# Parking the convolution's inputs and outputs in DRAM, keeping the second half's residual in SBUF, and moving some seven-product sums to GpSimd

A Trainium2 kernel in Tile, reviewed for correctness before it was run.

## The reference

~~~python
import math
import jax, jax.numpy as jnp
from jax import lax
import numpy as np
D_MODEL = 1024
BATCH = 1
SEQ = 256
DEPTH = 2
DEC_BATCH = 1
DEC_SEQ = 1024
PAST_LEN = 128
N_MIXERS = 2
N_ATTN_LAYERS = (DEPTH + 1) // 2
N_CONV_LAYERS = DEPTH // 2
HEAD_DIM = 64
N_HEADS = D_MODEL // HEAD_DIM
N_KV_HEADS = 4
GROUP = N_HEADS // N_KV_HEADS
Q_DIM = N_HEADS * HEAD_DIM
KV_DIM = N_KV_HEADS * HEAD_DIM
QKV_DIM = Q_DIM + 2 * KV_DIM
Q_BLOCK = 128
GRID_W = 64
ROPE_AXIS_DIM = HEAD_DIM // 2
ROPE_THETA = 10000.0
CONV_WIDTH = 31
CONV_PAD = CONV_WIDTH // 2
FFN_DIM = ((8 * D_MODEL + 3 * 256 - 1) // (3 * 256)) * 256
RMS_EPS = 1e-6
LN_EPS = 1e-5
kernel_name = "hybrid_axial_gqa_conformer_encoder"
def _rms_norm(x, g):
    xf = x.astype(jnp.float32)
    y = xf * lax.rsqrt(jnp.mean(xf * xf, axis=-1, keepdims=True) + RMS_EPS)
    return (y * g.astype(jnp.float32)).astype(x.dtype)
def _layer_norm(x, g, b):
    xf = x.astype(jnp.float32)
    mu = jnp.mean(xf, axis=-1, keepdims=True)
    xc = xf - mu
    var = jnp.mean(xc * xc, axis=-1, keepdims=True)
    y = xc * lax.rsqrt(var + LN_EPS)
    return (y * g.astype(jnp.float32) + b.astype(jnp.float32)).astype(x.dtype)
def _axial_rope_tables(seq_len):
    rows = seq_len // GRID_W
    row_ids = jnp.repeat(jnp.arange(rows, dtype=jnp.float32), GRID_W)
    col_ids = jnp.tile(jnp.arange(GRID_W, dtype=jnp.float32), rows)
    inv_freq = ROPE_THETA ** (-jnp.arange(0, ROPE_AXIS_DIM, 2, dtype=jnp.float32) / ROPE_AXIS_DIM)
    ang_r = row_ids[:, None] * inv_freq[None, :]
    ang_c = col_ids[:, None] * inv_freq[None, :]
    return jnp.cos(ang_r), jnp.sin(ang_r), jnp.cos(ang_c), jnp.sin(ang_c)
def _rotate_half(x, cos, sin):
    f = x.shape[-1] // 2
    x1, x2 = x[..., :f], x[..., f:]
    c = cos[:, None, :]
    s = sin[:, None, :]
    return jnp.concatenate([x1 * c - x2 * s, x2 * c + x1 * s], axis=-1)
def _apply_axial_rope(x, tables):
    cos_r, sin_r, cos_c, sin_c = tables
    xf = x.astype(jnp.float32)
    xr = _rotate_half(xf[..., :ROPE_AXIS_DIM], cos_r, sin_r)
    xc = _rotate_half(xf[..., ROPE_AXIS_DIM:], cos_c, sin_c)
    return jnp.concatenate([xr, xc], axis=-1).astype(x.dtype)
def _attention(h, w_qkv, q_norm_g, k_norm_g, w_o):
    B, S, _ = h.shape
    qkv = h @ w_qkv
    q = qkv[..., :Q_DIM].reshape(B, S, N_HEADS, HEAD_DIM)
    k = qkv[..., Q_DIM:Q_DIM + KV_DIM].reshape(B, S, N_KV_HEADS, HEAD_DIM)
    v = qkv[..., Q_DIM + KV_DIM:].reshape(B, S, N_KV_HEADS, HEAD_DIM)
    tables = _axial_rope_tables(S)
    scale = 1.0 / math.sqrt(HEAD_DIM)
    q = _apply_axial_rope(_rms_norm(q, q_norm_g), tables) * jnp.asarray(scale, dtype=h.dtype)
    k = _apply_axial_rope(_rms_norm(k, k_norm_g), tables)
    n_blk = S // Q_BLOCK
    qb = q.reshape(B, n_blk, Q_BLOCK, N_KV_HEADS, GROUP, HEAD_DIM).transpose(1, 0, 2, 3, 4, 5)
    def one_block(q_blk):
        s = jnp.einsum('bqkgd,bskd->bkgqs', q_blk, k, preferred_element_type=jnp.float32)
        p = jax.nn.softmax(s, axis=-1).astype(v.dtype)
        return jnp.einsum('bkgqs,bskd->bqkgd', p, v)
    o = lax.map(one_block, qb)
    o = o.transpose(1, 0, 2, 3, 4, 5).reshape(B, S, Q_DIM)
    return o @ w_o
def _conformer_conv(h, w_in, b_in, dw_w, dw_b, ln_g, ln_b, w_out, b_out):
    C = h.shape[-1]
    u = h @ w_in + b_in
    a, gate = u[..., :C], u[..., C:]
    u = a * jax.nn.sigmoid(gate)
    u = lax.conv_general_dilated(
        u, dw_w[:, None, :], window_strides=(1,), padding=[(CONV_PAD, CONV_PAD)],
        dimension_numbers=('NWC', 'WIO', 'NWC'), feature_group_count=C) + dw_b
    u = jax.nn.silu(_layer_norm(u, ln_g, ln_b))
    return u @ w_out + b_out
def _swiglu(h, w_gate, w_up, w_down):
    return (jax.nn.silu(h @ w_gate) * (h @ w_up)) @ w_down
def _trunk(x, attn_norm_g, w_qkv, q_norm_g, k_norm_g, w_o,
           conv_norm_g, conv_w_in, conv_b_in, dw_w, dw_b, conv_ln_g, conv_ln_b, conv_w_out, conv_b_out,
           ffn_norm_g, w_gate, w_up, w_down, final_norm_g):
    for i in range(DEPTH):
        j = i // N_MIXERS
        if i % N_MIXERS == 0:
            x = x + _attention(_rms_norm(x, attn_norm_g[j]), w_qkv[j], q_norm_g[j], k_norm_g[j], w_o[j])
        else:
            x = x + _conformer_conv(_rms_norm(x, conv_norm_g[j]), conv_w_in[j], conv_b_in[j], dw_w[j], dw_b[j],
                                    conv_ln_g[j], conv_ln_b[j], conv_w_out[j], conv_b_out[j])
        x = x + _swiglu(_rms_norm(x, ffn_norm_g[i]), w_gate[i], w_up[i], w_down[i])
    return _rms_norm(x, final_norm_g)
def setup_inputs(seed: int = 0) -> dict:
    key = jax.random.key(seed)
    ks = jax.random.split(key, 24)
    f32 = jnp.float32
    def w(k, shape, fan_in):
        return jax.random.normal(k, shape, f32) * (fan_in ** -0.5)
    def gain(k, shape):
        return 1.0 + 0.02 * jax.random.normal(k, shape, f32)
    def bias(k, shape):
        return 0.02 * jax.random.normal(k, shape, f32)
    D, F, NA, NC = D_MODEL, FFN_DIM, N_ATTN_LAYERS, N_CONV_LAYERS
    return {
        "x_prompt": jax.random.normal(ks[0], (BATCH, SEQ, D), f32),
        "x_sample": jax.random.normal(ks[1], (DEC_BATCH, DEC_SEQ, D), f32),
        "attn_norm_g": gain(ks[2], (NA, D)),
        "w_qkv": w(ks[3], (NA, D, QKV_DIM), D),
        "q_norm_g": gain(ks[4], (NA, HEAD_DIM)),
        "k_norm_g": gain(ks[5], (NA, HEAD_DIM)),
        "w_o": w(ks[6], (NA, Q_DIM, D), Q_DIM),
        "conv_norm_g": gain(ks[7], (NC, D)),
        "conv_w_in": w(ks[8], (NC, D, 2 * D), D),
        "conv_b_in": bias(ks[9], (NC, 2 * D)),
        "dw_w": w(ks[10], (NC, CONV_WIDTH, D), CONV_WIDTH),
        "dw_b": bias(ks[11], (NC, D)),
        "conv_ln_g": gain(ks[12], (NC, D)),
        "conv_ln_b": bias(ks[13], (NC, D)),
        "conv_w_out": w(ks[14], (NC, D, D), D),
        "conv_b_out": bias(ks[15], (NC, D)),
        "ffn_norm_g": gain(ks[16], (DEPTH, D)),
        "w_gate": w(ks[17], (DEPTH, D, F), D),
        "w_up": w(ks[18], (DEPTH, D, F), D),
        "w_down": w(ks[19], (DEPTH, F, D), F),
        "final_norm_g": gain(ks[20], (D,)),
    }
def reference(x_prompt, x_sample, attn_norm_g, w_qkv, q_norm_g, k_norm_g, w_o,
              conv_norm_g, conv_w_in, conv_b_in, dw_w, dw_b, conv_ln_g, conv_ln_b, conv_w_out, conv_b_out,
              ffn_norm_g, w_gate, w_up, w_down, final_norm_g):
    y_prompt = _trunk(x_prompt, attn_norm_g, w_qkv, q_norm_g, k_norm_g, w_o,
                      conv_norm_g, conv_w_in, conv_b_in, dw_w, dw_b, conv_ln_g, conv_ln_b, conv_w_out, conv_b_out,
                      ffn_norm_g, w_gate, w_up, w_down, final_norm_g)
    y_sample = _trunk(x_sample, attn_norm_g, w_qkv, q_norm_g, k_norm_g, w_o,
                      conv_norm_g, conv_w_in, conv_b_in, dw_w, dw_b, conv_ln_g, conv_ln_b, conv_w_out, conv_b_out,
                      ffn_norm_g, w_gate, w_up, w_down, final_norm_g)
    return (y_prompt, y_sample)
_first_inputs = setup_inputs
def setup_inputs(seed=0):
    import zlib
    import numpy as np
    out = dict(_first_inputs(seed))
    spreads = {}
    factors = {'attn_norm_g': 8.0,
     'q_norm_g': 8.0,
     'k_norm_g': 8.0,
     'conv_norm_g': 29.365,
     'conv_b_in': 28.198,
     'dw_b': 23.344,
     'conv_ln_g': 36.487,
     'conv_ln_b': 35.28,
     'conv_b_out': 26.228,
     'ffn_norm_g': 2.845,
     'final_norm_g': 8.729}
    for name, (base, spread) in spreads.items():
        noise = np.random.default_rng([zlib.crc32(name.encode()), seed]).standard_normal(out[name].shape)
        drawn = base * np.exp(spread * noise) if base else spread * noise
        out[name] = __import__('jax').numpy.asarray(drawn.astype(out[name].dtype))
    for name, factor in factors.items():
        out[name] = (out[name] * factor).astype(out[name].dtype)
    return out
_narrow_inputs = setup_inputs
def setup_inputs(seed=0):
    out = dict(_narrow_inputs(seed))
    wider = {'conv_ln_g': 3.42, 'conv_ln_b': 3.35, 'conv_b_out': 3.33, 'final_norm_g': 3.33}
    for name, times in wider.items():
        mean = out[name].mean()
        out[name] = (mean + times * (out[name] - mean)).astype(out[name].dtype)
    return out
_drawn_inputs = setup_inputs
def setup_inputs(seed=0):
    import zlib
    import numpy as np
    out = dict(_drawn_inputs(seed))
    spreads = {}
    factors = {}
    for name, (base, spread) in spreads.items():
        noise = np.random.default_rng([zlib.crc32(name.encode()), seed]).standard_normal(out[name].shape)
        drawn = base * np.exp(spread * noise) if base else spread * noise
        out[name] = __import__('jax').numpy.asarray(drawn.astype(out[name].dtype))
    for name, factor in factors.items():
        out[name] = (out[name] * factor).astype(out[name].dtype)
    return out
~~~

## The kernel before

This version passed the check below.

Parts that the change does not touch are left out, as marked.

~~~python
from contextlib import ExitStack
import numpy as np
import concourse.bass as bass
import concourse.tile as tile
from concourse import mybir
from concourse.masks import make_identity
from concourse._compat import with_exitstack
F32 = mybir.dt.float32
F32R = mybir.dt.float32r
I32 = mybir.dt.int32
AF = mybir.ActivationFunctionType
ALU = mybir.AluOpType
AX = mybir.AxisListType
PSUM = bass.MemoryType.PSUM
DRAM = bass.MemoryType.DRAM
P = 128
D = 1024
NK = D // P
SP, SS = 256, 1024
T = SP + SS
NT = T // P
HD = 64
FF = 2816
CW = 31
PAD = CW // 2
RMS_EPS = 1e-6
LN_EPS = 1e-5
SLOT = 688
(R_CONV, R_F0, R_F1, R_DWB, R_LNG, R_LNB, R_BOUT, R_BA, R_BG, R_DW) = range(10)
NROW = R_DW + CW
class Half:
    def __init__(self, lo, hi):
        self.lo, self.hi = lo, hi
        self.len = hi - lo
        self.n = self.len // 2
        self.per = next(k for k in (3, 4) if self.n % k == 0 and self.n // k <= P)
        self.w = self.n // self.per
        self.nst = 2 * self.per
HA, HB = Half(0, 640), Half(640, 1280)
CA, CB = Half(0, 624), Half(624, 1280)
GAP = PAD + 1
WEIGHTS, RAW, THIRDS = 5, 4, 2
FOLLOW = 2
LAG = 7
AHEAD = 2
SLOTS, SQUARES, LOADS = 48, 3, 3
RATE, RATE0 = 5, 4
WAIT = 12
PE_ACT = {mybir.EngineType.PE, mybir.EngineType.Activation}
PE_DVE = {mybir.EngineType.PE, mybir.EngineType.DVE}
@with_exitstack
def trunk(ctx: ExitStack, tc: tile.TileContext, a: dict):
    nc = tc.nc
    V, S, PE, GP = nc.vector, nc.scalar, nc.tensor, nc.gpsimd
    dram = ctx.enter_context(tc.tile_pool(name="dram", bufs=1, space=DRAM))
    q_d = [dram.tile([T, D], F32, name=f"q_d{i}") for i in range(2)]
    o_d = dram.tile([D, T], F32, name="o_d")
    x_d = dram.tile([D, T], F32, name="x_d")
    w7_d = {(m, f): dram.tile([P, 7, D], F32, name=f"w7_{m}_{f}") for m in ("w_gate", "w_up") for f in range(0, FF // P, 2)}
    const = ctx.enter_context(tc.tile_pool(name="const", bufs=1))
    small = ctx.enter_context(tc.tile_pool(name="small", bufs=4))
    wp = ctx.enter_context(tc.tile_pool(name="wp", bufs=1))
    ident = const.tile([P, P], F32, name="ident")
    make_identity(nc, ident)
    ident_r = const.tile([P, P], F32R, name="ident_r")
    V.tensor_copy(out=ident_r, in_=ident)
    mean_m = const.tile([P, P], F32, name="mean_m")
    GP.memset(mean_m, 1.0 / D)
    ones = const.tile([P, 1], F32, name="ones")
    GP.memset(ones, 1.0)
    cols = const.tile([P, NK, NROW], F32, name="cols")
    def col(ct, r):
        return cols[:, ct, r:r + 1]
    def rsqrt(*args):
# ... lines 75 to 77 left out
    def rsqrt_steps(v, shape, scale, eps):
        rows = shape[0]
        w = small.tile([P, 8], F32, name="rs_w")[:rows, :shape[1]]
        V.tensor_scalar(out=w, in0=v, scalar1=scale, scalar2=eps, op0=ALU.mult, op1=ALU.add)
        r = small.tile([P, 8], F32, name="rs_r", bufs=5)[:rows, :shape[1]]
        yield r
        for _ in newton(w, r, *(small.tile([P, 8], dt, name=f"rs_{n}")[:rows, :shape[1]]
# ... lines 85 to 87 left out
    def newton(w, r, yi, y0, t):
        V.tensor_scalar(out=yi, in0=w.bitcast(I32), scalar1=1, scalar2=None, op0=ALU.logical_shift_right)
        yield
        V.tensor_scalar(out=y0, in0=yi, scalar1=-1, scalar2=0x5F3759DF, op0=ALU.mult, op1=ALU.add)
        V.tensor_scalar(out=w, in0=w, scalar1=-0.5, scalar2=None, op0=ALU.mult)
        yield
# ... lines 94 to 108 left out
    def weights(src, g=None, room=None):
        raw = wp.tile([P, D], F32, tag="raw", bufs=RAW, name="raw")
# ... lines 111 to 113 left out
        hl = pool.tile([P, 2, D], F32R, tag=tag, bufs=bufs, name="hl")
# ... lines 115 to 120 left out
    def seven(src1, src2, keep=None):
        q = D // 2
        def parts(raw, at_k):
            n = 2 if at_k < 6 else 1
            if n == 2:
                hl = wp.tile([P, 2, D], F32R, tag="hl", bufs=WEIGHTS, name="hl")
            else:
                hl = hp.tile([P, 2, q], F32R, tag="h3", bufs=THIRDS, name="h3")
# ... lines 129 to 138 left out
        else:
            a, b = (wp.tile([P, D], F32, tag="raw", bufs=RAW, name="raw") for _ in range(2))
# ... lines 141 to 143 left out
            third = hp.tile([P, q], F32, tag="third", bufs=THIRDS, name="third")
# ... lines 145 to 156 left out
    kvp = tc.alloc_tile_pool(name="kvp", bufs=1, side="right")
    k_h = kvp.tile([P, 4, T], F32R, name="k_h")
    k_l = kvp.tile([P, 4, T], F32R, name="k_l")
    v_hl = kvp.tile([P, NT, 4, 2, HD], F32R, name="v_hl")
    r_q = [[kvp.tile([P, NT // 2, 8], F32, name=f"r_q{cg}{b}") for b in range(2)] for cg in range(2)]
    with tc.tile_pool(name="qa", bufs=1) as qa, tc.tile_pool(name="qt", bufs=2, space=PSUM) as qt, \
            tc.tile_pool(name="qm", bufs=4, space=PSUM) as qm, \
            tc.manual_schedule(engines=PE_ACT):
        rs = {}
        def load_x(t):
            x = qa.tile([P, D], F32, tag="x", bufs=2, name="x")
            (nc.sync if t < 2 else nc.gpsimd).dma_start(x, x_rows(t))
            return x
        def room():
            return qa.tile([P, 2, NK, P], F32R, tag="hn", bufs=5, name="hn")
        def prep(t, x=None, hl=None):
            x = load_x(t) if x is None else x
            ps = qt.tile([P, NK, P], F32, tag="tr", name="tr")
# ... lines 175 to 178 left out
            ss = small.tile([P, 1], F32, name="ss")
# ... lines 180 to 184 left out
            r = qa.tile([P, 2], F32, tag="r", bufs=NT, name="r")
# ... lines 186 to 191 left out
        grow = qa.tile([P, 512], F32, tag="t2", bufs=1, name="grow")[:NK, :P]
        nc.scalar.dma_start(grow, a["attn_norm_g"][0].rearrange("(k p) -> k p", p=P))
        g_ps = qt.tile([P, NK], F32, tag="tr", name="g_ps")
        PE.transpose(g_ps, grow, ident[:NK, :NK])
        g_col = qa.tile([P, NK], F32, name="g_col")
# ... lines 197 to 212 left out
        raws = qa.tile([P, 2, 8, HD], F32, tag="x", bufs=2, name="raws")
# ... lines 214 to 216 left out
        def tables(name, scale):
            g = qa.tile([P, HD], F32, name=f"g_{name}")
# ... lines 219 to 221 left out
            c = qa.tile([P, 8, HD], F32, name=f"c_{name}")
            s = qa.tile([P, 8, HD], F32, name=f"s_{name}")
# ... lines 224 to 231 left out
        def rope(ps, nh, t, tabs, ss, adder=GP):
# ... lines 233 to 235 left out
            sq = qa.tile([P, 512], F32, tag="sq", bufs=1, name="sq")[:, :w]
            S.activation(out=sq, in_=ps, func=AF.Square)
            V.tensor_reduce(out=ss, in_=sq.rearrange("p (h d) -> p h d", d=HD), axis=AX.X, op=ALU.add)
            t1 = qa.tile([P, 512], F32, tag="t1", bufs=2, name="t1")[:, :w]
            V.tensor_tensor(out=t1.rearrange("p (h d) -> p h d", d=HD), in0=ps.rearrange("p (h d) -> p h d", d=HD),
                            in1=c[:, pt:pt + 1, :].to_broadcast([P, nh, HD]), op=ALU.mult)
            t2 = qa.tile([P, 512], F32, tag="t2", bufs=1, name="t2")[:, :w]
# ... lines 243 to 252 left out
        def project(hl, ws):
            ps = qm.tile([P, 512], F32, tag="mm", name="mm")
# ... lines 255 to 260 left out
        def columns():
            rows = wp.tile([P, D], F32, tag="raw", bufs=RAW, name="rows")
# ... lines 263 to 267 left out
            pc = qt.tile([P, NK, P], F32, tag="tr", name="pc")
# ... lines 269 to 273 left out
        def finish(ps, t, cg):
            if cg < 2:
                b, i = divmod(t, half)
                if i == 0:
                    sums[cg, b] = qa.tile([P, half, 8], F32, tag="sums", bufs=2, name="sums")
# ... lines 279 to 283 left out
                qs = qa.tile([P, 8, 2, HD], F32R, tag="qs", bufs=2, name="qs")
# ... lines 285 to 293 left out
                work = qa.tile([P, 512], F32, tag="kd", bufs=1, name="work").rearrange("p (a i h) -> p a i h", a=8, h=8)
# ... lines 295 to 301 left out
            kd = qa.tile([P, 4, 2, HD], F32, tag="kd", bufs=1, name="kd")
            ss = small.tile([P, 8], F32, name="ssh")[:, :4]
# ... lines 304 to 310 left out
            def turn():
                pk = qm.tile([P, 4, P], F32, tag="mm", name="pk")
# ... lines 313 to 345 left out
    with tc.tile_pool(name="at", bufs=1, reuse_waits="tile") as at, \
            tc.tile_pool(name="as", bufs=2, reuse_waits="tile", space=PSUM) as as_, \
            tc.tile_pool(name="ap", bufs=2, reuse_waits="tile", space=PSUM) as ap_, \
            tc.tile_pool(name="ao", bufs=2, reuse_waits="tile", space=PSUM) as ao_, \
# ... lines 350 to 358 left out
        def load_q(j, qt0, nq):
            q = at.tile([P, 4, 2, P], F32R, tag="q", bufs=3, name="q")
# ... lines 361 to 364 left out
        def turn_q(j, qt0, nq, h):
            w = nq * P
            q = q2s[j, qt0]
            ps = ap_.tile([P, 512], F32R, tag="pt", name="trq")
            for i in range(nq):
                PE.transpose(ps[:, i * P:(i + 1) * P], q[:, i, h, :], ident_r)
            q2 = at.tile([P, 512], F32R, tag=f"q2{h}", bufs=2, name=f"q2{h}")
            S.copy(out=q2[:, :w], in_=ps[:, :w].bitcast(F32))
            q2s[j, qt0, h] = q2
        class Unit:
# ... lines 375 to 384 left out
            def score(self, n, midway):
                s = as_.tile([P, 1024], F32, tag="s", name="s")
# ... lines 387 to 396 left out
            def peak(self, n):
                nm = small.tile([P, 4], F32, name="nm")
# ... lines 399 to 406 left out
            def soft(self, n):
                m = len(self.tiles[n])
                s, nm = self.s.pop(n), self.nm.pop(n)
                p = at.tile([P, 1024], F32, tag="p", bufs=12, name="p")
                l = small.tile([P, 4], F32, name="l")
# ... lines 412 to 416 left out
            def scale(self, n):
                m = len(self.tiles[n])
                p, l = self.l.pop(n)
                rl = small.tile([P, 4], F32, name="rl")
# ... lines 421 to 426 left out
            def turn(self, kt):
                ps = ap_.tile([P, 512], F32, tag="pt", name="pt")
                for n in range(4):
                    PE.transpose(ps[:, n * P:(n + 1) * P], self.p[n][:, kt * P:(kt + 1) * P], ident)
                ph = at.tile([P, 512], F32R, tag="ph", bufs=3, name="ph")
                pl = at.tile([P, 512], F32R, tag="pl", bufs=3, name="pl")
                split(ph, pl, ps)
                self.pt[kt] = (ph, pl)
            def values(self, kt):
                if kt == 0:
                    self.o = ao_.tile([P, 512], F32, tag="o", name="o")
# ... lines 438 to 443 left out
                os_ = at.tile([P, 512], F32, tag="os", bufs=3, name="os")
                S.copy(out=os_, in_=self.o)
                lo = at.tile([HD, 512], F32, tag="lo", bufs=2, name="lo")
# ... lines 447 to 459 left out
        WAT = [len(steps) - 40 - i for i in range(2)]
# ... lines 461 to 468 left out
        for s in range(-lead, len(steps)):
# ... lines 470 to 488 left out
            if s >= 0:
                u, kt = steps[s]
                u.values(kt)
                if (u.qt0, kt, u.j, u.h) == (6, 7, js[0], 1):
                    for k in range(NK):
                        if k % 3 == 0:
                            o_a.append(wp.tile([P, 3, 640], F32, tag="hl", bufs=WEIGHTS, name="o_a"))
                        nc.sync.dma_start(o_a[-1][:, k % 3, :], o_d[k * P:(k + 1) * P, HA.lo:HA.hi])
                if s in WAT:
                    c = slice(len(w_a) * P, (len(w_a) + 1) * P)
                    w_a.append(weights(a["w_o"][0][:, c].rearrange("(k p) c -> p k c", p=P)))
    kvp.release()
    sp = ctx.enter_context(tc.tile_pool(name="sp", bufs=SLOTS, reuse_waits="tile"))
    pp = ctx.enter_context(tc.tile_pool(name="pp", bufs=4, reuse_waits="tile", space=PSUM))
    hp = ctx.enter_context(tc.tile_pool(name="hp", bufs=1, reuse_waits="tile"))
    def slot(name, dt=F32):
        return sp.tile([P, SLOT], dt, tag="s", name=name)
    def loaded(name):
        return sp.tile([P, SLOT], F32, tag="ld", bufs=LOADS, name=name)
    def acc(name):
        return pp.tile([P, 2, 512], F32, tag="acc", name=name)
    def two(t, half):
        return t[:, :half.len].rearrange("p (c n) -> p c n", c=2)
    def mm(ps, wcol, acts, n, first, last):
        nk = len(acts)
        for k in range(nk):
            wh, wl = wcol(k)
            h, l = acts[k]
            for wt, xs, end in ((wh, (h, l), False), (wl, (h,), True)):
                for xi, x in enumerate(xs):
                    for c in range(2):
                        PE.matmul(ps[:, c, :n], wt, x[:, c * n:(c + 1) * n],
                                  start=first and k == 0 and not end and xi == 0, stop=last and k == nk - 1 and end)
    def wkp(src, c0, ready=None):
        hl = ready or weights(src[:, c0:c0 + P].rearrange("(k p) c -> p k c", p=P))
        return lambda k: (hl[:, 0, k * P:(k + 1) * P], hl[:, 1, k * P:(k + 1) * P])
    def hl_pair(name):
        return slot(name + "h", F32R), slot(name + "l", F32R)
    def row_sum(tiles, ln):
        tot = sp.tile([P, SLOT], F32, tag="sq", bufs=SQUARES, name="tot")
        for i, x in enumerate(tiles[1:]):
            GP.tensor_tensor(out=tot[:, :ln], in0=(tot if i else tiles[0])[:, :ln], in1=x[:, :ln], op=ALU.add)
        return tot
    class Total:
        def __init__(self, ln):
            self.ln, self.tot = ln, None
        def add(self, x):
            new = sp.tile([P, SLOT], F32, tag="sq", bufs=SQUARES, name="sq")[:, :self.ln]
            S.activation(out=new, in_=x[:, :self.ln], func=AF.Square)
            if self.tot is None:
                self.tot = new
            else:
                GP.tensor_tensor(out=self.tot, in0=self.tot, in1=new, op=ALU.add)
    def stats(xs, half, eps, box, wait=2):
        tot = Total(half.len)
        for x in xs:
            tot.add(x)
        for _ in range(wait):
            yield
        yield from factors(tot, half, eps, box)
    def factors(tot, half, eps, box):
        tot = getattr(tot, "tot", tot)
        st = acc("st")[:, 0, :half.nst]
        for j in range(half.nst):
            PE.matmul(st[:half.w, j:j + 1], tot[:, j * half.w:(j + 1) * half.w], ones, start=True, stop=True)
        box.append(rsqrt(st[:half.w, :], (half.w, half.nst), 1.0 / D, eps))
        yield
    def spread(r, half):
        bc = acc("bc")
        for j in range(half.nst):
            c, i = divmod(j, half.per)
            PE.matmul(bc[:, c, i * half.w:(i + 1) * half.w], r[:, j:j + 1].to_broadcast([half.w, P]),
                      ident[:half.w, :half.w], start=True, stop=True)
        return bc[:, :, :half.n]
    def norm(xs, half, row, out, box=None):
        if box is None:
            box = []
# ... lines 566 to 568 left out
        for ct in range(NK):
# ... lines 570 to 575 left out
            yield
    def norm7(half, row, ops, load, box, later=None):
        n = half.n
        bc = spread(box[0], half)
        for k in range(NK // 2):
            f = []
            for ct in (k, k + NK // 2):
                x = load(ct)
                f.append(slot("hf"))
                V.scalar_tensor_tensor(out=two(f[-1], half), in0=two(x, half), scalar=col(ct, row), in1=bc,
                                       op0=ALU.mult, op1=ALU.mult)
                yield
            sums = seven_right(f[0][:, :n], f[0][:, n:2 * n], f[1], n, ops)
            for pair, x in sums:
                if later is None:
                    cut7(ops, n, pair, x)
                else:
                    later.append((pair, x))
            yield
    def cut7(ops, n, pair, x):
        h, l = hl_pair("b")
        split(h[:, :2 * n], l[:, :2 * n], x[:, :2 * n])
        for i, c in zip(pair, (slice(0, n), slice(n, 2 * n))):
            ops[i].append((h[:, c], l[:, c]))
    def seven_right(b11, b12, low, n, ops):
        b21, b22 = low[:, :n], low[:, n:2 * n]
        t12, t34 = slot("t12"), slot("t34")
        t1, t2, t3, t4 = t12[:, :n], t12[:, n:2 * n], t34[:, :n], t34[:, n:2 * n]
        p1 = slot("b1", F32R)
        split(p1[:, :n], p1[:, n:2 * n], b11)
        ops[1].append((p1[:, :n], p1[:, n:2 * n]))
        V.tensor_tensor(out=t1, in0=b12, in1=b11, op=ALU.subtract)
        V.tensor_tensor(out=t2, in0=b22, in1=t1, op=ALU.subtract)
        V.tensor_tensor(out=t3, in0=b22, in1=b12, op=ALU.subtract)
        V.tensor_tensor(out=t4, in0=b21, in1=t2, op=ALU.subtract)
        cut7(ops, n, (2, 3), low)
        return ((5, 6), t12), ((7, 4), t34)
    def product(ps, left, right, first):
        for k, ((wh, wl), (h, l)) in enumerate(zip(left, right)):
            PE.matmul(ps, wh, h, start=first and k == 0, stop=False, skip_group_check=True)
            PE.matmul(ps, wh, l, start=False, stop=False, skip_group_check=True)
            PE.matmul(ps, wl, h, start=False, stop=k == len(right) - 1, skip_group_check=True)
    def two_blocks(layer, name, f, ops, n, corner, load):
        keep = w7_d[name, f] if layer == 0 else None
        src = a[name][layer]
        left = seven(*(None if load else src[:, g * P:(g + 1) * P].rearrange("(k p) c -> p k c", p=P)
                       for g in (f, f + 1)), keep)
        y, x, zz = (acc(name)[:, 0, :n] for name in "yxz")
        r1, r2 = slot("r1"), slot("r2")
        c11, c12, c21, c22 = r1[:, :n], r1[:, n:2 * n], r2[:, :n], r2[:, n:2 * n]
        product(y, left(1), ops[1], True)
        S.copy(out=c11, in_=y)
        product(x, left(2), ops[2], True)
        V.tensor_tensor(out=c11, in0=x, in1=c11, op=ALU.add)
        product(y, left(6), ops[6], False)
        S.copy(out=c12, in_=y)
        product(zz, left(5), ops[5], True)
        S.copy(out=c21, in_=zz)
        product(y, left(7), ops[7], False)
        V.tensor_tensor(out=c22, in0=y, in1=c21, op=ALU.add)
        product(zz, left(3), ops[3], False)
        V.tensor_tensor(out=c12, in0=zz, in1=c12, op=ALU.add)
        product(y, left(4), ops[4], False)
        corner(y, c21)
        return r1, r2
    def heads(half, out):
        for k in range(NK):
            if half is HA:
                o = o_a[k // 3][:, k % 3, :]
            else:
                o = loaded("o")[:, :half.len]
                nc.sync.dma_start(o, o_d[k * P:(k + 1) * P, half.lo:half.hi])
            h, l = hl_pair("o")
            split(h[:, :half.len], l[:, :half.len], o)
            out.append((h, l))
            yield
    def attn_out(half, os_, xs, each, cts=range(NK)):
        for ct in cts:
            old = loaded("old")
            c = slice(ct * P, (ct + 1) * P)
            if half is HA:
                xt = old[:, :half.len].rearrange("p (t c) -> p t c", c=P)
                n = SP // P
                nc.sync.dma_start(xt[:, :n, :], a["x_prompt"][0, :, c].rearrange("(t p) c -> p t c", p=P))
                nc.sync.dma_start(xt[:, n:, :], a["x_sample"][0, :half.hi - SP, c].rearrange("(t p) c -> p t c", p=P))
            else:
                nc.sync.dma_start(old[:, :half.len], x_d[c, half.lo:half.hi])
            w = wkp(a["w_o"][0], ct * P, w_a.pop(0) if w_a else None)
            ps = acc("wo")
            mm(ps, w, os_, half.n, True, True)
            x = slot("x")
            if half is HA:
                px = acc("px").rearrange("p c n -> p (c n)")
                for i in range(NT // 2):
                    PE.transpose(px[:, i * P:(i + 1) * P], xt[:, i, :], ident)
                S.copy(out=x[:, :half.len], in_=px[:, :half.len])
                old = x
            V.tensor_tensor(out=two(x, half), in0=ps[:, :, :half.n], in1=two(old, half), op=ALU.add)
            if xs is not None:
                xs.append(x)
            each(ct, x)
            yield
    def ffn(layer, hn, xs, half, groups, closing=None, each=None, load=False, stored=False):
        ln, n = half.len, half.n
        last = groups[-1][-1]
        paired = isinstance(hn, dict)
        def up(f):
            wg = wkp(a["w_gate"][layer], f * P)
            pg = acc("pg")
            mm(pg, wg, hn, n, True, True)
            yield False
            sg = slot("sg")
            S.activation(out=two(sg, half), in_=pg[:, :, :n], func=AF.Silu)
            wu = wkp(a["w_up"][layer], f * P)
            pu = acc("pu")
            mm(pu, wu, hn, n, True, True)
            V.tensor_tensor(out=two(sg, half), in0=pu[:, :, :n], in1=two(sg, half), op=ALU.mult)
            h, l = hl_pair("h")
            split(h[:, :ln], l[:, :ln], sg[:, :ln])
            hs[f] = h, l
            yield f == last
        def up2(f):
            def gate_corner(ps, row):
                S.activation(out=row, in_=ps, func=AF.Silu)
            g1, g2 = two_blocks(layer, "w_gate", f, hn, n, gate_corner, load)
            S.activation(out=g1[:, :ln], in_=g1[:, :ln], func=AF.Silu)
            S.activation(out=g2[:, n:ln], in_=g2[:, n:ln], func=AF.Silu)
            yield False
            def up_corner(ps, row):
                V.tensor_tensor(out=row, in0=ps, in1=g2[:, :n], op=ALU.mult)
            u1, u2 = two_blocks(layer, "w_up", f, hn, n, up_corner, load)
            V.tensor_tensor(out=u1[:, :ln], in0=u1[:, :ln], in1=g1[:, :ln], op=ALU.mult)
            V.tensor_tensor(out=u2[:, n:ln], in0=u2[:, n:ln], in1=g2[:, n:ln], op=ALU.mult)
            for g, u in ((f, u1), (f + 1, u2)):
                h, l = hl_pair("h")
                split(h[:, :ln], l[:, :ln], u[:, :ln])
                hs[g] = h, l
            yield f + 1 == last
        def ups(fs):
            for f in fs:
                yield from up(f)
        def down(fs, seen):
            wd = [weights(a["w_down"][layer, f * P:(f + 1) * P, :].unsqueeze(1)) for f in fs]
            acts = [hs.pop(f) for f in fs]
            for ct in range(NK):
                pd = acc("pd")
                o = slice(ct * P, (ct + 1) * P)
                if stored:
                    old = loaded("old")
                    nc.sync.dma_start(old[:, :ln], x_d[o, half.lo:half.hi])
                    if fs[-1] == FF // P - 1:
                        x = slot("x")
                        xs.append(x)
                    else:
                        x = old
                else:
                    x = old = xs[ct]
                mm(pd, lambda k: (wd[k][:, 0, o], wd[k][:, 1, o]), acts, n, True, True)
                V.tensor_tensor(out=two(x, half), in0=pd[:, :, :n], in1=two(old, half), op=ALU.add)
                if stored and x is old:
                    nc.gpsimd.dma_start(x_d[o, half.lo:half.hi], x[:, :ln])
                if each is not None and fs[-1] == last:
                    each(ct)
                if ct % 2:
                    yield seen
        hs = {}
        prev = None
        for fs in groups:
            ending = fs[-1] == last
            if paired:
                g = up2(fs[0])
                yield next(g)
                if ending:
                    yield from g
                if prev is not None:
                    yield from down(prev, ending)
                yield from g
            else:
                early = fs if closing is not None and ending else fs[:1]
                yield from ups(early)
                if prev is not None:
                    yield from down(prev, len(early) == len(fs) and ending)
                yield from ups(fs[len(early):])
            prev = fs
        if closing is None:
            yield from down(prev, True)
        else:
            closing += [(f, hs[f]) for f in prev]
    def spill(xs, half):
        for ct in range(NK):
            put(ct, xs[ct], half)
    def put(ct, x, half):
        nc.scalar.dma_start(x_d[ct * P:(ct + 1) * P, half.lo:half.hi], x[:, :half.len])
    def taken(half):
        tot = Total(half.len)
        def take(ct, x):
            tot.add(x)
            put(ct, x, half)
        return tot, take
    def stored(half):
        def load(ct):
            x = loaded("xb")
            nc.sync.dma_start(x[:, :half.len], x_d[ct * P:(ct + 1) * P, half.lo:half.hi])
            return x
        return load
    def sevens():
        return {i: [] for i in range(1, 8)}
    def first(*steps):
        for g in steps:
            yield from g
    halo = hp.tile([P, NK, 2 * PAD + 1], F32, name="halo")
    def conv_in(hn, half, us):
        at_a = half is HA
        cuts = ((0, SP), (SP, half.len)) if at_a else ((0, half.n), (half.n, half.len))
        for ct in range(NK):
            u = slot("u")
            if at_a:
                GP.memset(u[:, 0:PAD], 0.0)
                GP.memset(u[:, PAD + SP:PAD + SP + GAP], 0.0)
                dst = (PAD, PAD + SP + GAP)
            else:
                GP.memset(u[:, 2 * PAD + 1 + half.len:2 * PAD + 1 + half.len + PAD], 0.0)
                GP.tensor_copy(out=u[:, :2 * PAD + 1], in_=halo[:, ct, :])
                dst = (2 * PAD + 1, 2 * PAD + 1 + half.n)
            out = []
            for part in range(2):
                w = wkp(a["conv_w_in"][0], part * D + ct * P)
                ps = acc("ci")
                for k in range(NK):
                    wh, wl = w(k)
                    h, l = hn[k]
                    for wt, xx, end in ((wh, (h, l), False), (wl, (h,), True)):
                        for xi, x in enumerate(xx):
                            for c, (lo, hi) in enumerate(cuts):
                                PE.matmul(ps[:, c, :hi - lo], wt, x[:, lo:hi],
                                          start=k == 0 and not end and xi == 0, stop=k == NK - 1 and end)
                out.append(ps)
                if part == 0:
                    yield
            sg = slot("sg")
            for c, (lo, hi) in enumerate(cuts):
                m = hi - lo
                S.activation(out=sg[:, lo:hi], in_=out[1][:, c, :m], func=AF.Sigmoid, bias=col(ct, R_BG))
                V.scalar_tensor_tensor(out=u[:, dst[c]:dst[c] + m], in0=out[0][:, c, :m], scalar=col(ct, R_BA),
                                       in1=sg[:, lo:hi], op0=ALU.add, op1=ALU.mult)
            if at_a:
                end = PAD + SP + GAP + half.len - SP
                GP.tensor_copy(out=halo[:, ct, :], in_=u[:, end - 2 * PAD - 1:end])
            us.append(u)
            yield
    def conv_mid(us, ln, cs, box):
        grid = Half(0, ln)
        for ct in range(NK):
            while len(us) <= ct:
                yield
            c = slot("c")
            V.tensor_scalar(out=c[:, :ln], in0=us[ct][:, :ln], scalar1=col(ct, R_DW), scalar2=col(ct, R_DWB),
                            op0=ALU.mult, op1=ALU.add)
            for k in range(1, CW):
                yield
                V.scalar_tensor_tensor(out=c[:, :ln], in0=us[ct][:, k:k + ln], scalar=col(ct, R_DW + k),
                                       in1=c[:, :ln], op0=ALU.mult, op1=ALU.add)
            cs.append(c)
            us[ct] = None
        tot = row_sum(cs, ln)
        for _ in range(WAIT):
            yield
        mu = acc("mu")
        for c in range(2):
            PE.matmul(mu[:, c, :grid.n], mean_m, tot[:, c * grid.n:(c + 1) * grid.n], start=True, stop=True)
        for c in cs:
            V.tensor_tensor(out=two(c, grid), in0=two(c, grid), in1=mu[:, :, :grid.n], op=ALU.subtract)
            yield
        yield from stats(cs, grid, LN_EPS, box, WAIT)
    def conv_norm(cs, box, ln, half, out):
        grid = Half(0, ln)
        bc = spread(box[0], grid)
        for ct in range(NK):
            c, cs[ct] = cs[ct], None
            V.tensor_tensor(out=two(c, grid), in0=two(c, grid), in1=bc, op=ALU.mult)
            y = slot("y")
            if ln == half.len:
                parts = ((0, 0, ln),)
            else:
                parts = ((0, 0, SP), (SP, SP + GAP, half.len - SP))
            for d, s, m in parts:
                S.activation(out=y[:, d:d + m], in_=c[:, s:s + m], func=AF.Silu, scale=col(ct, R_LNG),
                             bias=col(ct, R_LNB))
            h, l = hl_pair("y")
            split(h[:, :half.len], l[:, :half.len], y[:, :half.len])
            out.append((h, l))
            yield
    def conv_out(ys, half, xs):
        for ct in range(NK):
            old = loaded("old")
            nc.sync.dma_start(old[:, :half.len], x_d[ct * P:(ct + 1) * P, half.lo:half.hi])
            w = wkp(a["conv_w_out"][0], ct * P)
            ps = acc("co")
            mm(ps, w, ys, half.n, True, True)
            x = slot("x")
            V.scalar_tensor_tensor(out=two(x, half), in0=ps[:, :, :half.n], scalar=col(ct, R_BOUT), in1=two(old, half),
                                   op0=ALU.add, op1=ALU.add)
            xs.append(x)
            yield
    gf = hp.tile([P, D], F32, tag="row", name="gf")
    nc.scalar.dma_start(gf, a["final_norm_g"].unsqueeze(0).to_broadcast([P, D]))
    def final(tot, half):
        box = []
        yield from factors(tot, half, RMS_EPS, box)
        r = box[0]
        w = half.w
        def load(j):
            got = []
            for c in range(0, NK, NK // 2):
# ... lines 890 to 896 left out
        for j in range(half.nst):
# ... lines 898 to 904 left out
            for c in (slice(0, 512), slice(512, D)):
                y = sp.tile([P, SLOT], F32, tag="sq", bufs=SQUARES, name="yo")[:, :512]
# ... lines 907 to 913 left out
    def close(layer, rest, xs, half):
# ... lines 915 to 917 left out
        def turn(lo, hi):
# ... lines 919 to 922 left out
            ss = small.tile([P, 8], F32, name="ssh")
# ... lines 924 to 926 left out
        def finish(ps, ss, lo, hi):
# ... lines 928 to 931 left out
            for cc in cs:
# ... lines 933 to 935 left out
                yield
        def advance(steps):
            while running and steps:
                g = running.pop(0)
# ... lines 940 to 963 left out
        advance(1000)
    def groups(*sizes):
        out, f = [], 0
        for s in sizes:
            out.append(list(range(f, f + s)))
            f += s
        return out
    def both(a, b, rate):
        for _ in a:
            for _ in range(rate):
                next(b, None)
            yield
        while True:
            for _ in range(rate):
                next(b, None)
            yield
    def drive(main, bg=None, rate=1, early=None, rate0=1, finish=True):
        for seen in main:
            if early is not None and not seen:
                for _ in range(rate0):
                    next(early, None)
                continue
            for _ in early or ():
                pass
            for _ in range(rate if bg is not None else 0):
                next(bg, None)
        if finish:
            for _ in bg or ():
                pass
    with tc.manual_schedule(engines={mybir.EngineType.PE}):
        oa, ob, xa, xb, ha, hb = [], [], [], [], sevens(), sevens()
        pairs = groups(*[2] * (FF // P // 2))
        drive(heads(HA, oa))
        box, box_b = [], []
        tot_a = Total(HA.len)
        drive(attn_out(HA, oa, xa, lambda ct, x: tot_a.add(x)), heads(HB, ob))
        tot_b, take_b = taken(HB)
        drive(attn_out(HB, ob, None, take_b, range(NK // 2)),
              first(factors(tot_a, HA, RMS_EPS, box), norm7(HA, R_F0, ha, lambda ct: xa[ct], box)), 4)
        ob = []
        tot_a, take_a = taken(HA)
        drive(ffn(0, ha, xa, HA, pairs, None, lambda ct: take_a(ct, xa[ct])), heads(HB, ob), 2, iter(()))
        hc, u, c, y, box, box_a = [], [], [], [], [], []
        drive(attn_out(HB, ob, None, take_b, range(NK // 2, NK)),
              first(factors(tot_a, HA, RMS_EPS, box_a), norm(xa, HA, R_CONV, hc, box_a)), 3)
        xa, later = [], []
        w = CA.len + GAP
        bg = conv_mid(u, w, c, box)
        drive(conv_in(hc, HA, u),
              both(first(factors(tot_b, HB, RMS_EPS, box_b), norm7(HB, R_F0, hb, stored(HB), box_b, later)), bg, RATE0),
              1, finish=False)
        for pair, x in later:
            cut7(hb, HB.n, pair, x)
        drive(ffn(0, hb, xb, HB, pairs, load=True, stored=True), conv_norm(c, box, w, CA, y), 3, bg, RATE)
        xa, ha, hc = [], [], []
        drive(conv_out(y, CA, xa), norm(xb, HB, R_CONV, hc), 2)
        spill(xb, HB)
        u, c, y, box = [], [], [], []
        w = CB.len
        bg = conv_mid(u, w, c, box)
        drive(conv_in(hc, HB, u), both(norm(xa, CA, R_F1, ha), bg, RATE0), 1, finish=False)
        gs = groups(4, 4, 4, 2, 4, 4)
        drive(ffn(1, ha, xa, CA, gs[:-1]), conv_norm(c, box, w, CB, y), 3, bg, RATE)
        xb, hb, box, rest = [], sevens(), [], []
        drive(conv_out(y, CB, xb))
        tot, take = taken(CA)
        drive(ffn(1, ha, xa, CA, gs[-1:], None, lambda ct: take(ct, xa[ct])),
              norm7(CB, R_F1, hb, lambda ct: xb[ct], box), 3, stats(xb, CB, RMS_EPS, box))
        drive(ffn(1, hb, xb, CB, pairs, rest), final(tot, CA))
    with tc.manual_schedule(engines=PE_DVE):
        close(1, rest, xb, CB)
def rope_tables():
    t = np.arange(SS)
# ... lines 1037 to 1044 left out
_INS = ["x_prompt", "x_sample", "attn_norm_g", "w_qkv", "q_norm_g", "k_norm_g", "w_o", "conv_norm_g", "conv_w_in",
        "conv_b_in", "dw_w", "dw_b", "conv_ln_g", "conv_ln_b", "conv_w_out", "conv_b_out", "ffn_norm_g", "w_gate",
        "w_up", "w_down", "final_norm_g"]
_OUTS = [("y_prompt", (1, SP, D)), ("y_sample", (1, SS, D))]
def kernel(**inputs):
    import concourse.bacc as _bacc
    from concourse.bass_utils import run_bass_kernel_spmd as _run
    nc = _bacc.Bacc("TRN2", target_bir_lowering=False, num_devices=1, dynamic_dma_scratch_size=1024)
    arrays, aps = {}, {}
    for name in _INS:
        arr = np.ascontiguousarray(inputs[name])
        arrays[f"in_{name}_dram"] = arr
        aps[name] = nc.dram_tensor(f"in_{name}_dram", arr.shape, mybir.dt.from_np(arr.dtype), kind="ExternalInput").ap()
    tab = rope_tables()
    arrays["in_rope_dram"] = tab
    aps["rope"] = nc.dram_tensor("in_rope_dram", tab.shape, F32, kind="ExternalInput").ap()
    for i, (name, shape) in enumerate(_OUTS):
        aps[name] = nc.dram_tensor(f"out_{i}_dram", shape, F32, kind="ExternalOutput").ap()
# ... lines 1063 to 1067 left out
~~~

## The change

The convolution's gated input tiles and its outputs now pass through the DRAM tiles `u_d` and `c_d`, so the background convolution holds only two SBUF slots at a time. The freed slots let the first feed-forward keep the second half's residual `xb` in SBUF, without reloading and storing it for every group. The channel sum is accumulated as each convolution tile finishes, and the pre-additions of `seven_right` go to GpSimd to relieve VectorE. Pauses and a five/three split of the output projection give the normalisation factors time to arrive before TensorE needs them.

~~~diff
--- before.py
+++ after.py
@@ -55,8 +55,9 @@
     dram = ctx.enter_context(tc.tile_pool(name="dram", bufs=1, space=DRAM))
     q_d = [dram.tile([T, D], F32, name=f"q_d{i}") for i in range(2)]
     o_d = dram.tile([D, T], F32, name="o_d")
     x_d = dram.tile([D, T], F32, name="x_d")
+    u_d, c_d = (dram.tile([P, NK, SLOT], F32, name=name) for name in ("u_d", "c_d"))
     w7_d = {(m, f): dram.tile([P, 7, D], F32, name=f"w7_{m}_{f}") for m in ("w_gate", "w_up") for f in range(0, FF // P, 2)}
     const = ctx.enter_context(tc.tile_pool(name="const", bufs=1))
     small = ctx.enter_context(tc.tile_pool(name="small", bufs=4))
     wp = ctx.enter_context(tc.tile_pool(name="wp", bufs=1))
@@ -523,13 +524,8 @@
         hl = ready or weights(src[:, c0:c0 + P].rearrange("(k p) c -> p k c", p=P))
         return lambda k: (hl[:, 0, k * P:(k + 1) * P], hl[:, 1, k * P:(k + 1) * P])
     def hl_pair(name):
         return slot(name + "h", F32R), slot(name + "l", F32R)
-    def row_sum(tiles, ln):
-        tot = sp.tile([P, SLOT], F32, tag="sq", bufs=SQUARES, name="tot")
-        for i, x in enumerate(tiles[1:]):
-            GP.tensor_tensor(out=tot[:, :ln], in0=(tot if i else tiles[0])[:, :ln], in1=x[:, :ln], op=ALU.add)
-        return tot
     class Total:
         def __init__(self, ln):
             self.ln, self.tot = ln, None
         def add(self, x):
@@ -603,12 +599,12 @@
         t1, t2, t3, t4 = t12[:, :n], t12[:, n:2 * n], t34[:, :n], t34[:, n:2 * n]
         p1 = slot("b1", F32R)
         split(p1[:, :n], p1[:, n:2 * n], b11)
         ops[1].append((p1[:, :n], p1[:, n:2 * n]))
-        V.tensor_tensor(out=t1, in0=b12, in1=b11, op=ALU.subtract)
-        V.tensor_tensor(out=t2, in0=b22, in1=t1, op=ALU.subtract)
-        V.tensor_tensor(out=t3, in0=b22, in1=b12, op=ALU.subtract)
-        V.tensor_tensor(out=t4, in0=b21, in1=t2, op=ALU.subtract)
+        GP.tensor_tensor(out=t1, in0=b12, in1=b11, op=ALU.subtract)
+        GP.tensor_tensor(out=t2, in0=b22, in1=t1, op=ALU.subtract)
+        GP.tensor_tensor(out=t3, in0=b22, in1=b12, op=ALU.subtract)
+        GP.tensor_tensor(out=t4, in0=b21, in1=t2, op=ALU.subtract)
         cut7(ops, n, (2, 3), low)
         return ((5, 6), t12), ((7, 4), t34)
     def product(ps, left, right, first):
         for k, ((wh, wl), (h, l)) in enumerate(zip(left, right)):
@@ -674,9 +670,9 @@
             if xs is not None:
                 xs.append(x)
             each(ct, x)
             yield
-    def ffn(layer, hn, xs, half, groups, closing=None, each=None, load=False, stored=False):
+    def ffn(layer, hn, xs, half, groups, closing=None, each=None, load=False):
         ln, n = half.len, half.n
         last = groups[-1][-1]
         paired = isinstance(hn, dict)
         def up(f):
@@ -719,22 +715,10 @@
             acts = [hs.pop(f) for f in fs]
             for ct in range(NK):
                 pd = acc("pd")
                 o = slice(ct * P, (ct + 1) * P)
-                if stored:
-                    old = loaded("old")
-                    nc.sync.dma_start(old[:, :ln], x_d[o, half.lo:half.hi])
-                    if fs[-1] == FF // P - 1:
-                        x = slot("x")
-                        xs.append(x)
-                    else:
-                        x = old
-                else:
-                    x = old = xs[ct]
                 mm(pd, lambda k: (wd[k][:, 0, o], wd[k][:, 1, o]), acts, n, True, True)
-                V.tensor_tensor(out=two(x, half), in0=pd[:, :, :n], in1=two(old, half), op=ALU.add)
-                if stored and x is old:
-                    nc.gpsimd.dma_start(x_d[o, half.lo:half.hi], x[:, :ln])
+                V.tensor_tensor(out=two(xs[ct], half), in0=pd[:, :, :n], in1=two(xs[ct], half), op=ALU.add)
                 if each is not None and fs[-1] == last:
                     each(ct)
                 if ct % 2:
                     yield seen
@@ -779,8 +763,11 @@
             return x
         return load
     def sevens():
         return {i: [] for i in range(1, 8)}
+    def pause(steps):
+        for _ in range(steps):
+            yield
     def first(*steps):
         for g in steps:
             yield from g
     halo = hp.tile([P, NK, 2 * PAD + 1], F32, name="halo")
@@ -820,39 +807,59 @@
                                        in1=sg[:, lo:hi], op0=ALU.add, op1=ALU.mult)
             if at_a:
                 end = PAD + SP + GAP + half.len - SP
                 GP.tensor_copy(out=halo[:, ct, :], in_=u[:, end - 2 * PAD - 1:end])
-            us.append(u)
-            yield
-    def conv_mid(us, ln, cs, box):
+            ln = 2 * PAD + half.len + (GAP if at_a else 0)
+            nc.gpsimd.dma_start(u_d[:, ct, :ln], u[:, :ln])
+            us.append(ln)
+            yield
+    def shelved(ct, ln, tile=None):
+        if tile is not None:
+            nc.gpsimd.dma_start(c_d[:, ct, :ln], tile[:, :ln])
+            return tile
+        c = loaded("c")
+        nc.sync.dma_start(c[:, :ln], c_d[:, ct, :ln])
+        return c
+    def conv_mid(us, ln, box):
         grid = Half(0, ln)
+        tot = None
         for ct in range(NK):
             while len(us) <= ct:
                 yield
-            c = slot("c")
-            V.tensor_scalar(out=c[:, :ln], in0=us[ct][:, :ln], scalar1=col(ct, R_DW), scalar2=col(ct, R_DWB),
+            u, c = slot("u"), slot("c")
+            nc.sync.dma_start(u[:, :us[ct]], u_d[:, ct, :us[ct]])
+            V.tensor_scalar(out=c[:, :ln], in0=u[:, :ln], scalar1=col(ct, R_DW), scalar2=col(ct, R_DWB),
                             op0=ALU.mult, op1=ALU.add)
             for k in range(1, CW):
                 yield
-                V.scalar_tensor_tensor(out=c[:, :ln], in0=us[ct][:, k:k + ln], scalar=col(ct, R_DW + k),
+                V.scalar_tensor_tensor(out=c[:, :ln], in0=u[:, k:k + ln], scalar=col(ct, R_DW + k),
                                        in1=c[:, :ln], op0=ALU.mult, op1=ALU.add)
-            cs.append(c)
-            us[ct] = None
-        tot = row_sum(cs, ln)
+            if tot is None:
+                tot = sp.tile([P, SLOT], F32, tag="sq", bufs=SQUARES, name="tot")
+                GP.tensor_copy(out=tot[:, :ln], in_=c[:, :ln])
+            else:
+                GP.tensor_tensor(out=tot[:, :ln], in0=tot[:, :ln], in1=c[:, :ln], op=ALU.add)
+            shelved(ct, ln, c)
         for _ in range(WAIT):
             yield
         mu = acc("mu")
         for c in range(2):
             PE.matmul(mu[:, c, :grid.n], mean_m, tot[:, c * grid.n:(c + 1) * grid.n], start=True, stop=True)
-        for c in cs:
+        squares = Total(ln)
+        for ct in range(NK):
+            c = shelved(ct, ln)
             V.tensor_tensor(out=two(c, grid), in0=two(c, grid), in1=mu[:, :, :grid.n], op=ALU.subtract)
-            yield
-        yield from stats(cs, grid, LN_EPS, box, WAIT)
-    def conv_norm(cs, box, ln, half, out):
+            squares.add(c)
+            shelved(ct, ln, c)
+            yield
+        for _ in range(WAIT):
+            yield
+        yield from factors(squares, grid, LN_EPS, box)
+    def conv_norm(box, ln, half, out):
         grid = Half(0, ln)
         bc = spread(box[0], grid)
         for ct in range(NK):
-            c, cs[ct] = cs[ct], None
+            c = shelved(ct, ln)
             V.tensor_tensor(out=two(c, grid), in0=two(c, grid), in1=bc, op=ALU.mult)
             y = slot("y")
             if ln == half.len:
                 parts = ((0, 0, ln),)
@@ -997,34 +1004,37 @@
         box, box_b = [], []
         tot_a = Total(HA.len)
         drive(attn_out(HA, oa, xa, lambda ct, x: tot_a.add(x)), heads(HB, ob))
         tot_b, take_b = taken(HB)
-        drive(attn_out(HB, ob, None, take_b, range(NK // 2)),
-              first(factors(tot_a, HA, RMS_EPS, box), norm7(HA, R_F0, ha, lambda ct: xa[ct], box)), 4)
+        drive(attn_out(HB, ob, None, take_b, range(5)),
+              first(factors(tot_a, HA, RMS_EPS, box), pause(3), norm7(HA, R_F0, ha, lambda ct: xa[ct], box)), 4)
         ob = []
         tot_a, take_a = taken(HA)
         drive(ffn(0, ha, xa, HA, pairs, None, lambda ct: take_a(ct, xa[ct])), heads(HB, ob), 2, iter(()))
-        hc, u, c, y, box, box_a = [], [], [], [], [], []
-        drive(attn_out(HB, ob, None, take_b, range(NK // 2, NK)),
-              first(factors(tot_a, HA, RMS_EPS, box_a), norm(xa, HA, R_CONV, hc, box_a)), 3)
+        hc, u, y, box, box_a = [], [], [], [], []
+        drive(attn_out(HB, ob, None, take_b, range(5, NK)),
+              first(factors(tot_a, HA, RMS_EPS, box_a), pause(2), norm(xa, HA, R_CONV, hc, box_a)), 3)
         xa, later = [], []
         w = CA.len + GAP
-        bg = conv_mid(u, w, c, box)
+        bg = conv_mid(u, w, box)
         drive(conv_in(hc, HA, u),
-              both(first(factors(tot_b, HB, RMS_EPS, box_b), norm7(HB, R_F0, hb, stored(HB), box_b, later)), bg, RATE0),
+              both(first(factors(tot_b, HB, RMS_EPS, box_b), pause(2), norm7(HB, R_F0, hb, stored(HB), box_b, later)), bg, RATE0),
               1, finish=False)
         for pair, x in later:
             cut7(hb, HB.n, pair, x)
-        drive(ffn(0, hb, xb, HB, pairs, load=True, stored=True), conv_norm(c, box, w, CA, y), 3, bg, RATE)
+        for ct in range(NK):
+            xb.append(slot("x"))
+            nc.sync.dma_start(xb[ct][:, :HB.len], x_d[ct * P:(ct + 1) * P, HB.lo:HB.hi])
+        drive(ffn(0, hb, xb, HB, pairs, load=True), conv_norm(box, w, CA, y), 3, bg, RATE - 1)
         xa, ha, hc = [], [], []
         drive(conv_out(y, CA, xa), norm(xb, HB, R_CONV, hc), 2)
         spill(xb, HB)
-        u, c, y, box = [], [], [], []
+        u, y, box = [], [], []
         w = CB.len
-        bg = conv_mid(u, w, c, box)
+        bg = conv_mid(u, w, box)
         drive(conv_in(hc, HB, u), both(norm(xa, CA, R_F1, ha), bg, RATE0), 1, finish=False)
         gs = groups(4, 4, 4, 2, 4, 4)
-        drive(ffn(1, ha, xa, CA, gs[:-1]), conv_norm(c, box, w, CB, y), 3, bg, RATE)
+        drive(ffn(1, ha, xa, CA, gs[:-1]), conv_norm(box, w, CB, y), 3, bg, RATE)
         xb, hb, box, rest = [], sevens(), [], []
         drive(conv_out(y, CB, xb))
         tot, take = taken(CA)
         drive(ffn(1, ha, xa, CA, gs[-1:], None, lambda ct: take(ct, xa[ct])),
~~~

## The check

The check is the build for the chip, then a run in the instruction-level simulator with its race detector on. The run must end, and the outputs must be finite and agree with the reference within bounds. The ways it can end:

A. it passes
B. a data race: two accesses to the same memory (SBUF, PSUM or DRAM) that nothing orders, a PSUM bank conflict among them
C. a semaphore race: a wait that different increments can meet, or an increment or clear that is not ordered with a wait and can change what the wait sees
D. deadlock or hang: instructions wait on each other for ever, whether the build finds the cycle, the simulator stops, or the run times out
E. NaN or inf turns up in an output or on the way
F. wrong values: finite, but they differ from the reference by more than the check allows
G. a read of memory that was never written or still holds another tile's data, or an access out of bounds
H. the build refuses the kernel: no space, an operand or instruction that the hardware rules do not allow, or a check of the builder such as low-precision accumulation
I. the chip stops the program with an error

## The review, before the run

**Least trusted place: the width of the parked `u`.** `conv_in` now ends with `ln = 2 * PAD + half.len + (GAP if at_a else 0)`. It stores `u[:, :ln]` to `u_d` and passes `ln` on through `us`. Here PAD = 15, GAP = 16, and both halves have length 640.

Half A writes these columns of `u`:
- zeros in 0:15
- the prompt in 15:271
- zeros in 271:287
- the sample part in 287:671

The code's own `end = PAD + SP + GAP + half.len - SP` gives 671, but `ln` is 30 + 640 + 16 = 686. So `nc.gpsimd.dma_start(u_d[:, ct, :ln], u[:, :ln])` reads columns 671:686, which this `u` never wrote. `u` comes from `slot("u")`, one of 48 rotating slots, so those 15 columns still belong to the slot's earlier tile. That is an illegal read on the first trip (ct = 0). The arithmetic never consumes the surplus: `conv_mid` with ln = 640 reads at most column 669.

Half B writes the halo in 0:31, data in 31:671 and zeros in 671:686. It needs 686, but `ln` is 30 + 640 = 670, so 16 columns are never stored. `conv_mid` loads `u[:, :670]` into a fresh slot, then reads `u[:, k:k + ln]` with ln = CB.len = 656. At k = 30 that is 30:686, so every tap from k = 15 reads past what was loaded. Those values do feed the output. If half A were tolerated, half B would still read another tile's bytes.

The old code handed the `u` tile itself to `conv_mid`, which touched only written columns in both halves.

**Slots, tag "s" (48).**
- Output projection of HB: after ct = 3, the four `norm7` rounds ask for 28, beside `ob` 16 and `xa` 8, which is 52. The `ob` tiles are released by ct = 4's TensorE products. Those need weights, PSUM and `ob`, but no new "s" slot, so the later allocations wait and then proceed.
- First feed-forward of HB: `hb` 28, `xb` 8 and the convolution's 2 make 38. In every group but the last, `down(prev)` precedes the up products, so at most about 8 more are strictly needed there, giving 46. The convolution's own tiles drain without needing later allocations.
- Half-A `conv_in`: `hc` 16, partial `hb` plus `later` 20, `hf` 2, `u`/`sg` 2 and the convolution's 2 make 42.

**Tag "sq" (3).** `conv_mid`'s long-lived `tot`, one `Total` and one new square make three. `tot` is last read by the mean matmuls before `squares` starts. Safe.

**Tag "ld" (3).** Each `c` is loaded, changed and stored with no dependence on later loads. Safe.

**PSUM "acc" (4).** `mu` plus `y`, `x`, `zz` fills four. The subtractions that release `mu` depend only on loads from `c_d`. Safe.

**Generator counts.** `factors` 1, `pause` 2 and `norm7` 12 make 15 steps, against 16 yields of `conv_in`, so `later` is complete. About 213 convolution steps remain against 57 × 4 = 228, and `drive` exhausts `early` before `conv_norm` uses `box[0]`.

**Ordering in DRAM.** `u_d`, `c_d` and `x_d` are pool tiles, so writes and reads are ordered by tracked dependencies, including reuse for the second half. The writes of `x_d` for HB that the `xb` loads need precede them in the code.

**GpSimd move.** All operands of the four subtractions are FP32 SBUF tiles. The Trainium skill's GPSIMD Engine Reference rules out PSUM operands, and none is used here.

**Numerics.** The running sum keeps the same order of addition as `row_sum`. The residual additions are unchanged.

A 2%, B 2%, C 1%, D 5%, E 7%, F 4%, G 76%, H 2%, I 1%.

Forecast: G

## The result

The version read memory that it had not written, or went out of bounds.

~~~text
RuntimeError: Attempt to read data for sbuf tensor u_13313 (id: 2107) accessed memory that's potentially conflicting with
  - p_7519 (line 411, id: 1546)
~~~

## The repair

A later version passed the same check. Against the failing version:

~~~diff
--- before.py
+++ after.py
@@ -802,19 +802,19 @@
             sg = slot("sg")
             for c, (lo, hi) in enumerate(cuts):
                 m = hi - lo
                 S.activation(out=sg[:, lo:hi], in_=out[1][:, c, :m], func=AF.Sigmoid, bias=col(ct, R_BG))
                 V.scalar_tensor_tensor(out=u[:, dst[c]:dst[c] + m], in0=out[0][:, c, :m], scalar=col(ct, R_BA),
                                        in1=sg[:, lo:hi], op0=ALU.add, op1=ALU.mult)
             if at_a:
                 end = PAD + SP + GAP + half.len - SP
                 GP.tensor_copy(out=halo[:, ct, :], in_=u[:, end - 2 * PAD - 1:end])
-            ln = 2 * PAD + half.len + (GAP if at_a else 0)
+            ln = PAD + half.len + (GAP if at_a else 2 * PAD + 1)
             nc.gpsimd.dma_start(u_d[:, ct, :ln], u[:, :ln])
             us.append(ln)
             yield
     def shelved(ct, ln, tile=None):
         if tile is not None:
             nc.gpsimd.dma_start(c_d[:, ct, :ln], tile[:, :ln])
             return tile
         c = loaded("c")
         nc.sync.dma_start(c[:, :ln], c_d[:, ct, :ln])
~~~

## Why

**The fault.** The new line in `conv_in`, `ln = 2 * PAD + half.len + (GAP if at_a else 0)`, does not match the columns of `u` that the lines above it write. PAD is 15, GAP is 16, SP is 256, and both halves are 640 long.

In half A the function writes:
- zeros in 0:15
- the prompt in 15:271
- zeros in 271:287
- the sample part in 287:671

That is 671 columns without a hole. There is no right pad, but the formula counts two pads and gives 686.

The next line, `nc.gpsimd.dma_start(u_d[:, ct, :ln], u[:, :ln])`, therefore reads columns 671:686, which this tile never wrote. The simulator refused a read of a tile named `u` because its bytes still belonged to `p_7519`, line 411. The only tile named `p` printed above is the attention probability tile `p = at.tile([P, 1024], F32, tag="p", bufs=12, name="p")`. Its place in the listing, shifted by the one line added near the top, fits 411. The pool `at` had closed, and `sp` was allocated afterwards. The slot users printed above before this point fill at most 640 columns, so the tail of a slot can still carry attention data.

In half B the same formula is wrong in the other direction. `u` holds the halo in 0:31, data in 31:671 and zeros in 671:686, but `ln` is 670. `conv_mid` loads 670 columns and, with 656 outputs and taps up to 30, reads to column 686. That is a second illegal read from the same line.

**The repair.** It changes one line: `ln = PAD + half.len + (GAP if at_a else 2 * PAD + 1)`.
- Half A: 15 + 640 + 16 = 671, exactly what is written. `conv_mid` needs 30 + 640 = 670.
- Half B: 15 + 640 + 31 = 686, exactly what is written and exactly what 30 + 656 needs.

This cures both halves. No check is switched off and no filler is written; the stored range becomes the written range. The load in `conv_mid` follows by itself, because its width is `us[ct]`, the number appended after the store.

**What has nothing to do with it.** The `c_d` round trip, the running `tot`, the resident `xb`, the subtractions on GpSimd, the pauses, the 5/3 split and `RATE - 1` all stand unchanged in the version that passed.

**Not settled.** The message gives no instruction, half or trip. `conv_in` and `conv_mid` both now name a tile `u`. Half A's store comes first in code order and over-reads on every trip. Whichever trip raised it, the cause is the same line.

## On a chip

By the code, half A's surplus would be harmless, since columns 671:686 are copied out and back and no tap reads past column 669. Half B would do real harm: output columns 640 to 655 would use 16 columns of stale bytes in place of the last data column and the 15 zeros, and since the later steps work token by token (apart from the seven-product sums, whose mixing of columns cancels but for rounding while the values are finite), the last 16 tokens of `y_sample` would be wrong. This rests on the code alone; no chip run is shown.

## The review in hindsight

The review was right in both cause and letter. The deciding step was listing the column ranges that `conv_in` writes and holding their end against `ln`: 671 written against 686 read in half A, then 686 needed against 670 stored in half B. It also set the code's own `end` of 671 beside the formula, which shows the mismatch without any run.

Two statements are not fully confirmed by the message. "That is an illegal read on the first trip (ct = 0)" is true of the code, but the message does not show that the first trip raised the error. "Those 15 columns still belong to the slot's earlier tile" suggested an earlier user of the same rotating slot. The tool named `p_7519`, whose line fits the attention tile of the closed pool `at`. The review's reading could have been sharper here: the users of tag "s" printed before the first `u` fill at most 640 columns, so bytes at 671 are more likely to be left from what lay there before `sp` existed.

## What to carry to other kernels

When a tile that was handed over directly is instead copied out and back, the copy needs a width, and that width must not go past what the producer wrote and must cover what the consumer reads. Write both ranges out in numbers for every variant of the layout: here one formula was 15 columns too long for one half and 16 too short for the other. A surplus that no arithmetic uses can still fail the check, because the copy itself reads it. In a pool allocated after others have closed, the unwritten tail of a slot can belong to a tile of a much earlier phase.
